# A change to a kernel

A Trainium2 kernel in raw Bass for eight cores. Each change is traced through the code before it is run; then its result is given, and at the end why.

## The inputs

From the reference program:

~~~python
D_MODEL = 1024
BATCH = 1
SEQ = 512
DEPTH = 2
DEC_BATCH = 8
DEC_SEQ = 4
PAST_LEN = 4096
PAGE_SIZE = 128
N_EVEN = (DEPTH + 1) // 2
N_ODD = DEPTH // 2
D_A = D_MODEL // 2
CONV_W = 31
D_B = D_MODEL // 2
POOL_WINDOWS = (2, 4, 8, 16)
N_POOL_GROUPS = len(POOL_WINDOWS)
POOL_G = D_B // N_POOL_GROUPS
MAX_WIN = max(POOL_WINDOWS)
D_C = D_MODEL
H_C = 8
DH_C = D_C // H_C
CHUNK = 128
D_FF = 4 * D_MODEL
N_MOD = 6
EPS = 1e-6
kernel_name = "hybrid_conv_pool_gmlp_decoder_step"
_drawn_inputs = setup_inputs
def setup_inputs(seed: int = 0) -> dict:
    key = jax.random.key(seed)
    ks = iter(jax.random.split(key, 40))
    f32 = jnp.float32
    nrm = lambda shape, s: jax.random.normal(next(ks), shape, f32) * s
    gain = lambda shape: 1.0 + nrm(shape, 0.1)
    return {
        "x_prompt": nrm((BATCH, SEQ, D_MODEL), 1.0),
        "x_sample": nrm((DEC_BATCH, DEC_SEQ, D_MODEL), 1.0),
        "c_prompt": nrm((BATCH, D_MODEL), 1.0),
        "c_sample": nrm((DEC_BATCH, D_MODEL), 1.0),
        "state_conv": nrm((N_EVEN, DEC_BATCH, CONV_W - 1, D_A), 0.5),
        "state_pool": nrm((N_EVEN, DEC_BATCH, MAX_WIN - 1, D_B), 1.0),
        "w_ada": nrm((DEPTH, D_MODEL, N_MOD * D_MODEL), 0.5 * D_MODEL ** -0.5),
        "b_ada": nrm((DEPTH, N_MOD * D_MODEL), 0.1),
        "g_mix": gain((DEPTH, D_MODEL)),
        "g_ffn": gain((DEPTH, D_MODEL)),
        "w_in_ab": nrm((N_EVEN, D_MODEL, 2 * D_A + D_B), D_MODEL ** -0.5),
        "w_dw": nrm((N_EVEN, CONV_W, D_A), CONV_W ** -0.5),
        "b_dw": nrm((N_EVEN, D_A), 0.02),
        "g_conv_ln": gain((N_EVEN, D_A)),
        "b_conv_ln": nrm((N_EVEN, D_A), 0.02),
        "w_pool": nrm((N_EVEN, N_POOL_GROUPS, POOL_G, POOL_G), POOL_G ** -0.5),
        "s_pool": gain((N_EVEN, D_B)),
        "w_out_ab": nrm((N_EVEN, D_A + D_B, D_MODEL), (D_A + D_B) ** -0.5),
        "w_in_c": nrm((N_ODD, D_MODEL, 2 * D_C), D_MODEL ** -0.5),
        "g_v_ln": gain((N_ODD, D_C)),
        "b_v_ln": nrm((N_ODD, D_C), 0.02),
        "w_spatial": nrm((N_ODD, H_C, CHUNK, CHUNK), CHUNK ** -0.5),
        "b_spatial": gain((N_ODD, H_C, CHUNK)),
        "w_out_c": nrm((N_ODD, D_C, D_MODEL), D_C ** -0.5),
        "w_ffn1": nrm((DEPTH, D_MODEL, D_FF), D_MODEL ** -0.5),
        "w_ffn2": nrm((DEPTH, D_FF, D_MODEL), D_FF ** -0.5),
        "g_final": gain((D_MODEL,)),
    }
def setup_inputs(seed=0):
    import zlib
    import numpy as np
    out = dict(_drawn_inputs(seed))
    spreads = {}
    factors = {'b_dw': 8.0, 'g_conv_ln': 3.177, 'b_conv_ln': 23.103, 'b_v_ln': 2.96, 's_pool': 2.822}
    for name, (base, spread) in spreads.items():
        noise = np.random.default_rng([zlib.crc32(name.encode()), seed]).standard_normal(out[name].shape)
        drawn = base * np.exp(spread * noise) if base else spread * noise
        out[name] = __import__('jax').numpy.asarray(drawn.astype(out[name].dtype))
    for name, factor in factors.items():
        out[name] = (out[name] * factor).astype(out[name].dtype)
    return out
~~~

## The kernel

This version passes the check below. Parts that the changes do not touch are left out, as marked.

~~~python
from contextlib import ExitStack
import numpy as np
import concourse.bass as bass
from concourse import mybir
ALU = mybir.AluOpType
ACT = mybir.ActivationFunctionType
F32 = mybir.dt.float32
F32R = mybir.dt.float32r
CORES = 8
P = 128
D = 1024
KT = D // P
# ... lines 13 to 15 left out
CORE_OF = [ROLES.index(role) for role in range(CORES)]
SEQS = BATCH_S // (CORES - PROMPT_CORES)
DA = D // 2
AT = DA // P
TAPS = 31
HIST = TAPS - 1
# ... lines 22 to 28 stand in the diff
EPS = 1e-6
NMOD = 6
SH1, SC1, GT1, SH2, SC2, GT2 = range(NMOD)
KINDS = {SH1: 0, SC1: 1, SH2: 2, SC2: 3}
HALO = 32
SPLIT = 32
CONDS = 32
# ... lines 36 to 39 left out
LIVE = ((0, 0, SEQ_S), (FILLER, SEQ_S, SECOND), (1, SECOND, USED), (FILLER, USED, P))
GROUPS = 4
GW = D // GROUPS
BANK = 512
BLOCK = 2 * D
PITCH = BLOCK + 64
# ... lines 46 to 51 stand in the diff
POOL_DIAGS, ACT_DIAGS = 2 * D // P, 8
CONV_STEPS = DVE_TILES * TAPS + 1
OUT_AB_ORDER = (2, 3, 0, 1)
V_GMIX, V_GFFN = 0, 2 * KT
V_BADA = 4 * KT
V_BDW = V_BADA + 2 * len(KINDS) * KT
V_WDW = V_BDW + AT
V_GCLN = V_WDW + TAPS * AT
V_BCLN, V_SPOOL = V_GCLN + AT, V_GCLN + 2 * AT
# ... lines 61 to 66 left out
C_MASK, C_MASK_HALO = C_BAND_HALO + AT * REACH, C_BAND_HALO + AT * REACH + 1
# ... lines 68 to 70 left out
N_X, N_HALO, N_CONV, N_FFN0, N_ODD, N_V, N_FFN1, N_FINAL = range(8)
class Own:
    def __init__(self, eng, sem):
        self.eng, self.sem, self.n = eng, sem, 0
    def step(self, instruction):
        instruction.then_inc(self.sem, 1)
        self.n += 1
    def after(self):
        self.eng.wait_ge(self.sem, self.n)
def transposed_behind(order):
    return {order.index(("ffn2", layer, q, 0)) - 3: q for layer in (order[0][1],) for q in range(QUARTERS)}
def ffn_order(layer):
    steps = [("ffn1", 0), ("ffn1", 1), ("ffn2", 0), ("ffn1", 2), ("ffn2", 1), ("ffn1", 3), ("ffn2", 2), ("ffn2", 3)]
    return [(name, layer, q, c) for name, q in steps for c in range(4)]
def stream_order():
    def ada(layer, *kinds):
        return [("ada", layer, i, c) for i in kinds for c in range(4)]
    def four(name):
        return [(name, c) for c in range(4)]
    gate0, gate1, shift1, ffn0 = ada(0, GT1), ada(1, GT1), ada(1, SH1), ffn_order(0)
    late = [("late", c) for c in range(LATE)]
    out_ab = [("out_ab", c) for c in OUT_AB_ORDER]
# ... lines 93 to 99 stand in the diff
SPLIT_OF = {ORDER[n]: s for s, n in enumerate(SPLITS)}
BY_BANK = (("out_ab", OUT_AB_ORDER[-1]), ("out_c", 3), *[("ffn2", layer, QUARTERS - 1, 3) for layer in range(2)])
def psum_uses():
    uses = [(("ada", 0, SC1), "F1"), (("xt", N_X, 0), "T0"), (("xt", N_X, 1), "T1"), (("ada", 0, SH1), "Y"),
            ("halo_t", "F0"),
            ("in_ab", "F0"), ("in_ab_halo", "Y"), ("in_pool", "F1"),
# ... lines 106 to 109 left out
            (("xt", N_FFN0, 0), "T0"), (("xt", N_FFN0, 1), "T1"), (("gate", 0, GT2), "Y")]
    def ffn(layer):
        f, t = (lambda q: (("f", layer, q), f"F{q % 2}")), (lambda q: [(("ft", layer, q, b), f"T{b}") for b in range(2)])
        return [f(0), f(1), *t(0), (("ffn", layer), "Y"), f(2), *t(1), f(3), *t(2), *t(3)]
    uses += ffn(0)
    uses += [("g_v", "F1"), (("ada", 1, SC1), "F0"), ("b_v", "F1"), (("xt", N_ODD, 0), "T0"), (("xt", N_ODD, 1), "T1"),
# ... lines 116 to 123 stand in the diff
    for name, region in uses:
        of[name] = (region, count.get(region, 0))
        count[region] = count.get(region, 0) + 1
    return of
USE_OF = psum_uses()
def last_block(name):
    if name == "out_ab":
        return BLOCK_OF[(name, OUT_AB_ORDER[-1])]
    if name in ("in_ab", "in_v", "in_u", "out_c"):
        return BLOCK_OF[(name, 3)]
    if name == "in_ab_halo":
# ... lines 135 to 142 stand in the diff
        return BLOCK_OF[("ffn1", *name[1:], 3)]
    if name[0] == "ffn":
        return BLOCK_OF[("ffn2", name[1], QUARTERS - 1, 3)]
    return None
def full_counts():
    count, of = {}, {}
# ... lines 149 to 154 left out
PIECES = [(N_X, 0), (N_X, 1), ("mix", "pooled"), ("mix", "convolved"), (N_FFN0, 0), (N_FFN0, 1),
          *[("ft", 0, q, b) for q in range(QUARTERS) for b in range(2)], (N_ODD, 0), (N_ODD, 1), ("yt", 0), ("yt", 1),
          (N_FFN1, 0), (N_FFN1, 1), *[("ft", 1, q, b) for q in range(QUARTERS) for b in range(2)]]
PIECE_OF = {name: n for n, name in enumerate(PIECES)}
MADE_OF = {name: n for n, name in enumerate([name for name in PIECES if name[0] == "mix" or
                                             name[0] in (N_X, N_FFN0, N_ODD, N_FFN1)])}
ADDED_OF = {n: i for i, n in enumerate((N_FFN0, N_ODD, N_FFN1, N_FINAL))}
# ... lines 162 to 167 stand in the diff
    with ctx:
        def sb(name, shape, dt=F32, where=ctx):
            return where.enter_context(nc.sbuf_tensor(name, shape, dt))
        def sem(name):
            return ctx.enter_context(nc.semaphore(name))
        raw = sb("raw", [P, RING, BLOCK])
# ... lines 174 to 176 left out
        xn = sb("xn", [P, D])
# ... lines 178 to 181 left out
        gate_rows = sb("gate_rows", [P, 2, GW])
        gate_bias = sb("gate_bias", [P, 4, GW])
# ... lines 184 to 189 left out
        sel = sb("sel", [P, P])
        band = sb("band", [P, AT, P])
        cT = sb("cT", [P, KT, CONDS])
# ... lines 193 to 195 left out
        stat = sb("stat", [P, 8, 20])
        ones = sb("ones", [1, P])
        eps = sb("eps", [P, 1])
# ... lines 199 to 214 left out
        rows = broad[0:1, :, :]
# ... lines 216 to 221 left out
        g_v, b_v, g_final = [broad[:, i, :] for i in range(3)]
        psum = ctx.enter_context(nc.psum_tensor("psum", [P, 8, BANK], F32))
        region = {"F0": psum[:, 0:2, :], "F1": psum[:, 2:4, :], "T0": psum[:, 4:5, :], "T1": psum[:, 5:6, :],
                  "Y": psum[:, 6:8, :]}
        late_gates = psum[:, 2:6, :]
        raw_full = [sem(f"raw_full{i}") for i in range(RING)]
        psum_full = {n: sem(f"psum_full_{n}") for n in region}
        psum_free = {n: sem(f"psum_free_{n}") for n in region}
        block_used, hi_ready = sem("block_used"), sem("hi_ready")
# ... lines 231 to 236 left out
        dve_step, act_step, pool_step = sem("dve_step"), sem("act_step"), sem("pool_step")
# ... lines 238 to 241 left out
        late_full, late_rows, late_gate = sem("late_full"), sem("late_rows"), sem("late_gate")
        late_second, sum_copied = sem("late_second"), sem("sum_copied")
        halo_made, half_used, x_added = sem("halo_made"), sem("half_used"), sem("x_added")
        scaled = sem("scaled")
        added_ready, rstd_ready = sem("added_ready"), sem("rstd_ready")
# ... lines 247 to 253 left out
        out_ready = [sem(f"out_ready{b}") for b in range(2)]
        y_stored, state_stored, v_stored = sem("y_stored"), sem("state_stored"), sem("v_stored")
        def at(name):
            return region[USE_OF[name][0]]
        def full(eng, name):
# ... lines 259 to 261 left out
            else:
                eng.wait_ge(block_used, n + 1)
        def raw_landed(eng, n):
            eng.wait_ge(raw_full[n % RING], 16 * (n // RING + 1))
        def parts_ready(eng, s, half):
            eng.wait_ge(lo_ready, 2 * s + half + 1)
        def freed(name):
            return psum_free[USE_OF[name][0]]
        def wide(ap):
            return ap.rearrange("p b n -> p (b n)")
        block = ctx.enter_context(nc.Block())
        @block.sync
        def _(sp):
            def slot_free(n):
# ... lines 276 to 281 stand in the diff
                    sp.wait_ge(block_used, before + 1)
            def stream(lo, hi):
                for n in range(lo, hi):
                    slot_free(n)
                    sp.dma_start(raw[:, n % RING, :], I["stream"][n, :, 0:BLOCK]).then_inc(raw_full[n % RING], 16)
            sp.dma_start(early[:, :], I["early"]).then_inc(early_loaded, 16)
            stream(0, 1)
            sp.dma_start(x[:, :], I["x"]).then_inc(x_loaded, 16)
            stream(1, 2)
            sp.dma_start(x_halo[:, :], I["x_halo"]).then_inc(halo_loaded, 16)
            stream(2, RING)
            sp.dma_start(slot[:, :], I["slot"]).then_inc(slot_loaded, 16)
            sp.wait_ge(zeroed, 2)
            sp.dma_start(hist[0:LOADED, :], I["hist"]).then_inc(hist_loaded, 16)
            stream(RING, RING + 3)
            for g in range(GROUPS):
                sp.dma_start(gate_bias[32 * g:32 * g + COND, :, :], I["gate_bias"][g]).then_inc(bias_loaded, 16)
            sp.dma_start(w_pool[:, :, :], I["w_pool"]).then_inc(pool_w_loaded, 16)
            sp.dma_start(rows[:, :, :], I["rows"]).then_inc(rows_loaded, 16)
            stream(RING + 3, 2 * RING)
            sp.dma_start(ws_t[:, :, :], I["ws_t"]).then_inc(ws_loaded, 16)
# ... lines 303 to 313 stand in the diff
        @block.gpsimd
        def _(pool):
            g = nc.gpsimd
            own = Own(pool, pool_step)
            def kept(dst, keys, base, by_row, fill):
                own.after()
                return g.affine_select(out=dst, in_=dst, compare_op=ALU.is_ge, fill=fill, base=base, pattern=keys,
                                       channel_multiplier=by_row)
            def late_constants():
                own.step(g.memset(sel[:, :], 0.0))
                for i in range(GROUPS):
                    row = 32 * i
# ... lines 326 to 348 left out
            g.memset(cT[:, :, :], 0.0).then_inc(const_ready, 1)
            g.memset(eps[:, :], EPS).then_inc(const_ready, 1)
# ... lines 351 to 355 left out
            g.memset(gate_bias[:, :, :], 0.0).then_inc(zeroed, 1)
# ... lines 357 to 366 left out
            pool.wait_ge(tok_ready, 4)
            g.dma_start(O["state"][0:LOADED, :], hist[0:LOADED, :]).then_inc(state_stored, 16)
            g.dma_start(O["state"][LOADED:LOADED + TAIL, :], hist[P - TAIL:P, :]).then_inc(state_stored, 16)
            g.dma_start(O["state_halo"], hist_halo[:, :, :]).then_inc(state_stored, 16)
            pool.wait_ge(ws_loaded, 16)
            g.affine_select(out=ws_t[:, :, :], in_=ws_t[:, :, :], compare_op=ALU.is_ge, fill=0.0, base=0,
# ... lines 373 to 378 stand in the diff
                r_name, n = USE_OF[name]
                if n:
                    pe.wait_ge(psum_free[r_name], n)
                return region[r_name]
            def give(name, mm):
                mm.then_inc(psum_full[USE_OF[name][0]], 1)
            def piece_ready(name):
                pe.wait_ge(piece_lo, PIECE_OF[name] + 1)
            def transposes(name, src, rows_in):
                out = take(name)
                for i, ap in enumerate(src):
                    mm = nc.tensor.transpose(out[0:ap.shape[1], 0, i * rows_in:(i + 1) * rows_in], ap,
# ... lines 391 to 396 left out
            def broadcast(name, i):
                out = take(name)
                for b in range(2):
                    mm = nc.tensor.matmul(out[:, b, :], ones[:, :], rows[:, i, b * BANK:(b + 1) * BANK], start=True, stop=True)
                give(name, mm)
            def ada(layer, i, lo=0, hi=4):
                out = take(("ada", layer, i)) if lo == 0 else at(("ada", layer, i))
                for c in range(lo, hi):
                    n = BLOCK_OF[("ada", layer, i, c)]
                    raw_landed(pe, n)
                    for kk in range(2):
                        k = 2 * c + kk
# ... lines 409 to 415 stand in the diff
                out = take(("gate", layer, i))
                pe.wait_ge(gate_rows_ready, n + 1)
                for grp in (0, 2, 1, 3):
                    if grp == 1:
                        pe.wait_ge(gate_half, n + 1)
                    part = slice(32 * grp, 32 * grp + 32)
                    mm = nc.tensor.matmul(out[:, grp // 2, grp % 2 * GW:(grp % 2 + 1) * GW], sel[part, :],
                                          gate_rows[part, n % 2, :], start=True, stop=True, skip_group_check=True)
                    if grp == 2:
                        mm.then_inc(gate_half, 1)
                give(("gate", layer, i), mm)
            def late_ada():
# ... lines 428 to 469 stand in the diff
                for half in range(2):
                    parts_ready(pe, s, half)
                    n = (2 * s + half) % HALVES
                    w = (w_hi[:, n, :], w_lo[:, n, :])
                    for piece in range(2):
                        b, kk = (half, piece) if by_bank else (piece, half) if banks == 2 else (0, 2 * half + piece)
                        for i, (a, c) in enumerate(((0, 0), (0, 1), (1, 0))):
                            mm = nc.tensor.matmul(out[:, b, :], act[a][:, k0 + kk, :], w[c][:, piece * BANK:(piece + 1) * BANK],
                                                  start=(first and kk == 0 and i == 0),
                                                  stop=(last and kk == 4 // banks - 1 and i == 2), skip_group_check=True)
                    if half == 0:
                        mm.then_inc(half_used, 1)
                    elif signal:
                        mm.then_inc(block_used, 1)
            def halo_product(name, out, k0, parts, first, last):
# ... lines 485 to 487 left out
                for kk in range(kts):
                    for grp in range(GROUPS):
                        mm = nc.tensor.matmul(out[32 * grp:32 * grp + 32, 0:parts * P], h_halo[:, k0 + kk, :], w[:, kk, grp],
                                              start=(first and kk == 0), stop=(last and kk == kts - 1), skip_group_check=True)
                mm.then_inc(block_used, 1)
# ... lines 493 to 498 left out
            def ffn(layer, norm):
# ... lines 500 to 502 left out
                for n, (name, _, q, c) in enumerate(order):
# ... lines 504 to 509 left out
                    else:
# ... lines 511 to 514 left out
                        parts = (h_hi, h_lo) if q == QUARTERS - 1 else (ft_hi, ft_lo)
# ... lines 516 to 518 left out
                    if n in behind:
                        q = behind[n]
                        pe.wait_ge(square_ready, layer * QUARTERS + q + 1)
                        for b in range(2):
                            parts = [r[:, q % 2, k * P:(k + 1) * P] for k in range(4 * b, 4 * b + 4)]
# ... lines 524 to 550 left out
            def convolve(lo, hi):
                for tap in range(lo, hi):
                    first = HALO - HIST + tap
                    for bank, tile, matrix, n, ready, used in (
# ... lines 555 to 559 left out
                        if tap < TAPS - 1:
                            mm.then_inc(used, 1)
# ... lines 562 to 568 left out
            for i in range(AT):
# ... lines 570 to 572 left out
                mm = nc.tensor.matmul(out[:, 0, i * P:i * P + REACH], hist_halo[:, 1, :],
                                      slot[:, C_BAND_HALO + i * REACH:C_BAND_HALO + (i + 1) * REACH], start=False, stop=True,
                                      skip_group_check=True)
# ... lines 576 to 580 left out
            for i in range(AT):
                mm = nc.tensor.matmul(out[:, 0, i * P:(i + 1) * P], w_pool[:, i, :], d[:, i, :], start=True, stop=True,
                                      skip_group_check=True)
# ... lines 584 to 592 left out
            for bank in range(2):
                for j in range(AT):
                    mm = nc.tensor.transpose(out_n[:, bank, j * P:(j + 1) * P], conv_n[:, j * P:(j + 1) * P], ident)
# ... lines 596 to 630 left out
            for i in range(HEADS):
                mm = nc.tensor.matmul(out[:, i // 4, i % 4 * P:(i % 4 + 1) * P], ws_t[:, i, :], v[:, i * P:(i + 1) * P],
                                      start=True, stop=True, skip_group_check=True)
            give("spatial", mm)
            gate(1, GT1, 2)
            ada(1, SH2, 0, 3)
            pe.wait_ge(y_ready, 1)
            for b in range(2):
                transposes(("yt", b), [u[:, k * P:(k + 1) * P] for k in range(4 * b, 4 * b + 4)], P)
            ada(1, SH2, 3, 4)
# ... lines 641 to 647 stand in the diff
        @block.scalar
        def _(act):
            own = Own(act, act_step)
            sc = nc.scalar
            def half_hi(name, half):
                n, s = BLOCK_OF[name], SPLIT_OF[name]
                if s >= 2 and half == 0:
                    act.wait_ge(half_used, s - 1)
                elif s >= 2:
                    act.wait_ge(block_used, SPLITS[s - 2] + 1)
# ... lines 658 to 669 left out
            def std(norm):
                rows_in = HALO if norm == N_HALO else P
                act.wait_ge(var_ready, STD_OF[norm] + 1)
                sc.activation(stat[0:rows_in, norm, 15:16], stat[0:rows_in, norm, 14:15], ACT.Sqrt,
                              bias=eps[0:rows_in, :]).then_inc(std_ready, 1)
            def added_std(n, norm):
                act.wait_ge(x_added, 2 * n + 2)
                own.step(sc.activation(xn[:, :], x[:, :], ACT.Square, accum_out=stat[:, norm, 14:15]))
                own.after()
                sc.activation(stat[:, norm, 15:16], stat[:, norm, 14:15], ACT.Sqrt, scale=1.0 / D, bias=eps[:, :])\
                    .then_inc(added_ready, 1)
            def made_hi(dst, src, name):
                if name in MADE_OF:
                    act.wait_ge(piece_made, MADE_OF[name] + 1)
                sc.activation(dst, src, ACT.Copy).then_inc(piece_hi, 1)
# ... lines 685 to 691 left out
            def copy_out(dst, name, signal=None):
                full(act, name)
                sc.activation(dst, wide(at(name)), ACT.Copy).then_inc(freed(name), 1)
# ... lines 695 to 697 left out
            def diagonals(lo, hi):
                for tap in range(lo, hi):
# ... lines 700 to 702 left out
                    sc.activation(diag[:, tap % ACT_DIAGS, :], ident, ACT.Copy, scale=vec[:, w:w + 1]).then_inc(diag_ready, 1)
            def ffn(layer):
                order = ffn_order(layer)
                behind = transposed_behind(order)
                for n in range(len(order)):
# ... lines 708 to 711 left out
                    if name == "ffn1" and c == 3:
                        f = ("f", layer, q)
                        full(act, f)
                        if layer or q >= 2:
                            before = (layer, q - 2) if q >= 2 else (layer - 1, q + 2)
                            act.wait_ge(psum_full["T1"], FULL_OF[("ft", *before, 1)])
                        elif q == 0:
                            act.wait_ge(state_stored, 16 * 3)
                        sc.activation(r[:, q % 2, :], wide(at(f)), ACT.Relu).then_inc(relu_ready, 1)
                        act.wait_ge(relu_ready, layer * QUARTERS + q + 1)
                        act.sem_inc(freed(f), 1)
                        sc.activation(r[:, q % 2, :], r[:, q % 2, :], ACT.Square).then_inc(square_ready, 1)
# ... lines 724 to 726 left out
            sc.activation(c_sig[:, :, :], c_rows[:, :, :], ACT.Sigmoid).then_inc(c_sigmoid, 1)
# ... lines 728 to 738 left out
            sc.activation(sig[:, :], at("in_ab")[:, 1, :], ACT.Sigmoid).then_inc(sig_ready, 1)
            sc.activation(sig_halo[:, :], at("in_ab_halo")[:, 0, P:2 * P], ACT.Sigmoid).then_inc(sig_ready, 1)
# ... lines 741 to 747 left out
            sc.activation(a_ext[:, :, 0:HALO], at("a_halo_t")[:, 0, 0:AT * HALO].rearrange("p (j t) -> p j t", j=AT),
                          ACT.Copy).then_inc(a_ready, 1)
# ... lines 750 to 754 left out
            sc.activation(d[:, :, :], at("pool_d")[:, 0, :].rearrange("p (j t) -> p j t", j=AT), ACT.Copy).then_inc(d_ready, 1)
# ... lines 756 to 759 left out
            for i in range(AT):
                own.step(sc.activation(h[:, AT + i, :], at("pool_mix")[:, 0, i * P:(i + 1) * P], ACT.Copy,
                                       scale=vec[:, V_SPOOL + i:V_SPOOL + i + 1]))
# ... lines 763 to 772 left out
            for j in range(AT):
                sc.activation(affine_sig[:, j, :], at("conv_n")[:, 0, j * P:(j + 1) * P], ACT.Sigmoid,
                              bias=vec[:, V_BCLN + j:V_BCLN + j + 1], scale=vec[:, V_GCLN + j:V_GCLN + j + 1])\
# ... lines 776 to 801 left out
            sc.activation(u[:, :], wide(at("in_u")), ACT.Copy).then_inc(u_ready, 1)
# ... lines 803 to 810 left out
            norm_pieces_hi(N_FFN1, 1)
            half_hi(("ffn1", 1, 0, 0), 1)
            ffn_hi(1, 1, AHEAD)
            ffn(1)
            sum_ = wide(at(("ffn", 1)))
            act.wait_ge(half_used, SPLIT_OF[ORDER[last_block(("ffn", 1))]] + 1)
# ... lines 817 to 837 stand in the diff
            dv = nc.vector
            def half_lo(name, half):
                n, s = BLOCK_OF[name], SPLIT_OF[name]
                dve.wait_ge(hi_ready, 2 * s + half + 1)
                buf = (2 * s + half) % HALVES
                dv.tensor_tensor(w_lo[:, buf, :], raw[:, n % RING, half * D:(half + 1) * D],
# ... lines 844 to 858 left out
            def mean_square(norm, rows_in=P):
                joined(norm, 2, rows_in)
                mean, var, out = [stat[0:rows_in, norm, i:i + 1] for i in (12, 13, 14)]
                dv.scalar_tensor_tensor(out, mean, mean, var, ALU.mult, ALU.add).then_inc(var_ready, 1)
            def variance(norm, halves):
                moments(norm, halves)
                joined(norm, len(halves))
                dv.tensor_copy(stat[:, norm, 14:15], stat[:, norm, 13:14]).then_inc(var_ready, 1)
            def inverse_root(norm, rows_in=P):
                if norm in ADDED_OF:
                    dve.wait_ge(added_ready, ADDED_OF[norm] + 1)
# ... lines 870 to 874 left out
            def normalise(norm, dst, src, rows_in=P):
                dv.tensor_scalar(dst, src, inverse_root(norm, rows_in), None, ALU.mult).then_inc(xn_ready, 1)
            def modulation(layer, i):
                name, kind = ("ada", layer, i), KINDS[i]
                full(dve, name)
                own.after()
                dv.transpose(mod_t.rearrange("p k c -> p (k c)"), at(name)[:, 0, 0:GW]).then_inc(freed(name), 1)
# ... lines 882 to 884 left out
                bias = one.unsqueeze(2).broadcast_to([P, KT, 2])
# ... lines 886 to 894 left out
            def gate(layer, i, n):
                name = ("ada", layer, i)
                full(dve, name)
                dv.tensor_tensor(gate_rows[:, n % 2, :], at(name)[:, 0, 0:GW], gate_bias[:, n, :], ALU.add)\
                  .then_inc(gate_rows_ready, 1)
                dve.wait_ge(gate_rows_ready, n + 1)
                dve.sem_inc(freed(name), 1)
            def modulated(layer, norm, sh, sc):
                own.after()
                shift, scale = mod[:, layer, KINDS[sh]], mod[:, layer, KINDS[sc]]
                for b in range(2):
                    ks, name = slice(4 * b, 4 * b + 4), ("xt", norm, b)
                    full(dve, name)
                    for c, lo, hi in ((0, 0, SPLIT), (1, SPLIT, P)):
                        src = at(name)[:, 0, :].rearrange("p (k t) -> p k t", t=P)[:, :, lo:hi]
# ... lines 910 to 918 left out
            def piece(dst_lo, src, dst_hi, name):
                dve.wait_ge(piece_hi, PIECE_OF[name] + 1)
                return dv.tensor_tensor(dst_lo, src, dst_hi.bitcast(F32), ALU.subtract).then_inc(piece_lo, 1)
# ... lines 922 to 932 left out
            def add(cols):
                dv.tensor_tensor(x[:, cols], x[:, cols], xn[:, cols], ALU.add).then_inc(x_added, 1)
            def gated_add(name, n):
# ... lines 936 to 938 left out
                def product(cols):
                    out = wide(at(name))
                    own.step(dv.tensor_tensor(xn[:, cols], out[:, cols], gates[:, n % 2, cols], ALU.mult))
                product(FIRST)
                own.after()
                add(FIRST)
                full(dve, name)
                product(SECOND_BANK)
                own.after()
# ... lines 948 to 971 stand in the diff
            def ffn(layer):
                order = ffn_order(layer)
                behind = transposed_behind(order)
                for n in range(len(order)):
                    if n in behind:
                        q = behind[n]
                        lo, hi = (h_lo, h_hi) if q == QUARTERS - 1 else (ft_lo, ft_hi)
# ... lines 979 to 985 left out
            dv.tensor_tensor(cT[:, :, 0:COND], c_rows[:, :, :], c_sig[:, :, :], ALU.mult).then_inc(c_silu, 1)
# ... lines 987 to 998 left out
            for b in range(2):
                ks, name = slice(4 * b, 4 * b + 4), ("xt", N_X, b)
                full(dve, name)
                for c, lo, hi in sides:
                    scale = mod[:, 0, KINDS[SC1], ks, c:c + 1].broadcast_to([P, 4, hi - lo])
# ... lines 1004 to 1007 left out
            shift, scale = [mod[:, 0, KINDS[i], :, 0:1].broadcast_to([P, KT, HALO]) for i in (SH1, SC1)]
            full(dve, "halo_t")
            dv.tensor_tensor(h_halo[:, :, :], at("halo_t")[:, 0, 0:KT * HALO].rearrange("p (k t) -> p k t", k=KT), scale,
                             ALU.mult).then_inc(freed("halo_t"), 1)
            modulation(0, SH1)
            own.after()
            for b in range(2):
                ks = slice(4 * b, 4 * b + 4)
                for c, lo, hi in LIVE:
                    late = mod[:, 0, KINDS[SH1], ks, c:c + 1].broadcast_to([P, 4, hi - lo])
# ... lines 1018 to 1021 left out
            dv.tensor_tensor(h_halo[:, :, :], h_halo[:, :, :], shift, ALU.add).then_inc(halo_made, 1)
# ... lines 1023 to 1031 left out
            parts = ((hist[:, 0:DA], hist[:, DA:D], slot[:, C_MASK:C_MASK + 1], sig, "in_ab", DA),
                     (hist_halo[:, 0, :], hist_halo[:, 1, :], slot[:, C_MASK_HALO:C_MASK_HALO + 1], sig_halo, "in_ab_halo", P))
            for i, (past, _, mask, sigmoid, name, cols) in enumerate(parts):
                dve.wait_ge(sig_ready, i + 1)
                dv.tensor_tensor(sigmoid[:, :], at(name)[:, 0, 0:cols], sigmoid[:, :], ALU.mult).then_inc(freed(name), 1)
                dve.wait_ge(freed(name), USE_OF[name][1] + 1)
                dv.scalar_tensor_tensor(past, sigmoid[:, :], mask, past, ALU.mult, ALU.add).then_inc(tok_ready, 1)
# ... lines 1039 to 1056 left out
            for i, (_, past, mask, _, _, cols) in enumerate(parts):
                dv.scalar_tensor_tensor(past, at("in_pool")[:, i, 0:cols], mask, past, ALU.mult, ALU.add).then_inc(tok_ready, 1)
# ... lines 1059 to 1065 left out
            dv.tensor_tensor(acc[:, DVE_TILES:, :], at("conv_pe")[:, :, 0:P], bias, ALU.add).then_inc(conv_step, 1)
# ... lines 1067 to 1071 left out
            dv.tensor_scalar(conv_n[:, :], at("conv_t")[:, 0, :], stat[:, N_CONV, 12:13], inverse_root(N_CONV),
                             ALU.subtract, ALU.mult).then_inc(xn_ready, 1)
# ... lines 1074 to 1077 left out
            for j in range(AT):
                gain, bias = vec[:, V_GCLN + j:V_GCLN + j + 1], vec[:, V_BCLN + j:V_BCLN + j + 1]
# ... lines 1080 to 1083 left out
            dv.tensor_tensor(h[:, 0:AT, :], affine[:, :, :], affine_sig[:, :, :], ALU.mult).then_inc(piece_made, 1)
# ... lines 1085 to 1088 left out
            dve.wait_ge(bias_loaded, 16 * GROUPS)
# ... lines 1090 to 1114 left out
            dv.tensor_tensor(v[:, :], v[:, :], b_v, ALU.add).then_inc(v_ready, 1)
            full(dve, "spatial")
            dve.wait_ge(u_ready, 1)
            for i in range(HEADS):
                cols = slice(i * P, (i + 1) * P)
# ... lines 1120 to 1124 left out
            psum_pieces_lo(h_lo, h_hi, [("yt", 0), ("yt", 1)])
            four_lo("out_c")
            modulation(1, SH2)
            gated_add("out_c", 2)
            normalise(N_FFN1, xn[:, :], x[:, :])
            modulation(1, SC2)
# ... lines 1131 to 1147 stand in the diff
           "rows": [1, 3, D], "hist": [LOADED, D],
           "gate_bias": [GROUPS, COND, 4, GW], "w_pool": [P, AT, P], "ws_t": [P, HEADS, P]}
    outs = {"y": [P, D], "state": [LOADED + TAIL, D], "state_halo": [P, 2, P], "v": [LOADED, D]}
    I = {n: nc.dram_tensor(f"in_{n}", s, F32, kind="ExternalInput").ap() for n, s in ins.items()}
# ... lines 1152 to 1172 stand in the diff
        b = w["w_in_ab"][0][ROWS * c:ROWS * (c + 1), 0:D]
    elif kind == "in_pool":
        return w["w_in_ab"][0][4 * P * c:4 * P * (c + 1), D:].reshape(4, P, DA).transpose(1, 0, 2).reshape(P, BLOCK)
    elif kind == "in_v":
        b = w["w_in_c"][0][ROWS * c:ROWS * (c + 1), D:]
    elif kind == "in_u":
        b = w["w_in_c"][0][ROWS * c:ROWS * (c + 1), 0:D]
    elif kind == "ffn1":
        _, layer, q, _ = name
        b = w["w_ffn1"][layer][ROWS * c:ROWS * (c + 1), q * D:(q + 1) * D]
    elif kind == "ffn2":
        _, layer, q, _ = name
# ... lines 1185 to 1193 left out
def slot_constants(core):
    s = np.zeros((P, C_ALL), np.float32)
    for g, w in enumerate(WINDOWS):
        for t in range(REACH):
            count = min(w, t + 1) if core == 0 else w
# ... lines 1199 to 1211 left out
def kernel(**inputs):
# ... lines 1213 to 1215 left out
    stream = np.zeros((len(ORDER), P, PITCH), f32)
    for n, name in enumerate(ORDER):
        stream[n, :, 0:BLOCK] = weight_block(w, name)
    b_ada = w["b_ada"].reshape(2, NMOD, D)
    vec = np.ascontiguousarray(np.concatenate(
        [by_channel(w["g_mix"]), by_channel(w["g_ffn"]),
# ... lines 1222 to 1228 stand in the diff
    b_spatial = w["b_spatial"][0].T
    maps = []
    for core in ROLES:
        x, x_halo = np.zeros((P, D), f32), np.zeros((HALO, D), f32)
        c_rows, live = np.zeros((COND, D), f32), float(core < PROMPT_CORES)
        rows_bias = np.ascontiguousarray(gate_bias)
# ... lines 1235 to 1273 left out
        for at in (0, SECOND):
# ... lines 1275 to 1281 left out
~~~

## The check

Each version is built for the chip and then run in the instruction-level simulator with its race detector on. The run must end, and the outputs must be finite and agree with the reference within bounds. A version can fail by a data race, a semaphore race, a deadlock, NaN or inf, wrong values, a read of memory that it has not written, or a refusal by the build. The simulator fills memory that was never written with NaN and refuses most reads of bytes that still belong to an earlier tile.

## Change 1, to the kernel above

~~~diff
--- before.py
+++ after.py
@@ -22,7 +22,11 @@
 PHIST = 15
 WINDOWS = (2, 4, 8, 16)
 REACH = max(WINDOWS)
-LATE = 3
+LATE = 4
+LATE_COLS = ((0, 512), (512, 256), (768, 256))
+LATE_AT = (0, 128, 192)
+LATE_LAST = 6
+Y_SPLIT = 640
 FF = 4 * D
 QUARTERS = FF // D
 HEADS = 8
@@ -46,6 +50,7 @@
 ROWS = 2 * P
 RING = 11
 AHEAD = 3
+THIN_FROM, UNDER_WAY = 24, 3
 HALVES = 4
 DVE_TILES = AT - 2
 POOL_TILE, ACT_TILE = AT - 2, AT - 1
@@ -93,7 +98,7 @@
     return [*ada(0, SC1, SH1), *four("in_ab"), ("in_pool", 0), ("in_pool", 1), *ada(0, SH2, SC2), *gate0[:1],
             *out_ab[:2], *gate0[1:], *out_ab[2:], *ada(0, GT2), *shift1[:2], *ffn0[:2], *shift1[2:], *ffn0[2:],
             *ada(1, SC1), *gate1[:2], *four("in_v")[:2], *gate1[2:], *four("in_v")[2:], *four("in_u"), *ada(1, SH2),
-            *four("out_c"), *ada(1, SC2), *ada(1, GT2)[:1], *ffn_order(1), *late]
+            *four("out_c"), *ada(1, SC2), *ffn_order(1), *late]
 ORDER = stream_order()
 BLOCK_OF = {name: n for n, name in enumerate(ORDER)}
 SPLITS = [n for n, name in enumerate(ORDER) if name[0] not in ("ada", "late")]
@@ -116,8 +121,7 @@
              ("g_final", "Y"), (("ada", 1, GT1), "F1"),
              ("in_v", "F0"), ("in_u", "F1"), ("spatial", "F0"), (("gate", 1, GT1), "Y"), (("ada", 1, SH2), "F1"),
              (("yt", 0), "T0"), (("yt", 1), "T1"), ("out_c", "Y"),
-             (("ada", 1, SC2), "F0"), (("xt", N_FFN1, 0), "T0"), (("xt", N_FFN1, 1), "T1"),
-             (("ada", 1, GT2), "F1")]
+             (("ada", 1, SC2), "F0"), (("xt", N_FFN1, 0), "T0"), (("xt", N_FFN1, 1), "T1")]
     uses += ffn(1)
     uses += [("late", "F0"), ("late_gate", "F1"), ("late_gate_2", "T0"), ("late_gate_3", "T1")]
     count, of = {}, {}
@@ -135,8 +139,6 @@
         return BLOCK_OF[("in_ab", 3)]
     if name == "in_pool":
         return BLOCK_OF[("in_pool", 1)]
-    if name == ("ada", 1, GT2):
-        return BLOCK_OF[(*name, 0)]
     if name[0] == "ada":
         return BLOCK_OF[(*name, 3)]
     if name[0] == "f":
@@ -162,6 +164,7 @@
 STD_OF = {n: i for i, n in enumerate((N_X, N_HALO, N_CONV, N_V))}
 FIRST, SECOND_BANK = slice(0, BANK), slice(BANK, D)
 GATED = ("out_ab", ("ffn", 0), "out_c", ("ffn", 1))
+LAST_ADDED = 2 * (len(GATED) - 1) + len(LATE_COLS)
 XN_OF = {n: i for i, n in enumerate((N_X, N_HALO, N_CONV, N_FFN0, N_ODD, N_FFN1))}
 def decoder_step(nc, I, O):
     ctx = ExitStack()
@@ -276,6 +279,8 @@
                 before = n - RING
                 if before < 0:
                     return
+                if n >= THIN_FROM:
+                    raw_landed(sp, n - UNDER_WAY)
                 if ORDER[before] in SPLIT_OF and ORDER[before][0] not in ("in_ab", "in_pool"):
                     parts_ready(sp, SPLIT_OF[ORDER[before]], 1)
                 else:
@@ -303,11 +308,11 @@
             stream(2 * RING, len(ORDER) - 1)
             n = len(ORDER) - 1
             slot_free(n)
-            for half, landed in enumerate((raw_full[n % RING], late_second)):
-                cols = slice(half * D, (half + 1) * D)
-                sp.dma_start(raw[:, n % RING, cols], I["stream"][n, :, cols]).then_inc(landed, 16)
+            rest = LATE_LAST * LATE_COLS[-1][1]
+            sp.dma_start(raw[:, n % RING, 0:rest], I["stream"][n, :, 0:rest]).then_inc(raw_full[n % RING], 16)
+            sp.dma_start(raw[:, n % RING, rest:], I["stream"][n, :, rest:BLOCK]).then_inc(late_second, 16)
             sp.wait_ge(out_ready[0], 1)
-            sp.dma_start(O["y"][:, FIRST], xn[:, FIRST]).then_inc(y_stored, 16)
+            sp.dma_start(O["y"][:, 0:Y_SPLIT], xn[:, 0:Y_SPLIT]).then_inc(y_stored, 16)
             sp.wait_ge(y_stored, 16 * 2)
             sp.wait_ge(state_stored, 16 * 3)
             sp.wait_ge(v_stored, 16)
@@ -373,6 +378,8 @@
                             pattern=[[0, HEADS], [1, P]], channel_multiplier=-1).then_inc(ws_masked, 1)
             pool.wait_ge(v_ready, 1)
             g.dma_start(O["v"], v[0:LOADED, :]).then_inc(v_stored, 16)
+            pool.wait_ge(x_added, LAST_ADDED - 2)
+            g.tensor_tensor(u[:, FIRST], x[:, FIRST], g_final[:, FIRST], ALU.mult).then_inc(scaled, 1)
         @block.tensor
         def _(pe):
             def take(name):
@@ -409,7 +416,7 @@
                         for grp in range(GROUPS):
                             src = kk * D + grp * GW
                             mm = nc.tensor.matmul(out[32 * grp:32 * grp + 32, 0, 0:GW], cT[:, k, :],
-                                                  raw[:, n % RING, src:src + GW], start=(k == 0), stop=(k == KT - 1 or (layer, i, k) == (1, GT2, 1)),
+                                                  raw[:, n % RING, src:src + GW], start=(k == 0), stop=(k == KT - 1),
                                                   skip_group_check=True)
                     mm.then_inc(block_used, 1)
             def gate(layer, i, n):
@@ -428,42 +435,41 @@
                 out = take("late")
                 for name in ("late_gate", "late_gate_2", "late_gate_3"):
                     take(name)
-                def rows(n, k, half, src, width, first=False):
+                def rows(n, part, first, count):
+                    width = LATE_COLS[part][1]
+                    at_ = LATE_AT[part] if part == 2 else 0
+                    each = width // GROUPS
+                    for kk in range(count):
+                        k = first + kk
+                        for grp in range(GROUPS):
+                            src = (k * width + grp * each) % BLOCK
+                            mm = nc.tensor.matmul(out[32 * grp:32 * grp + 32, part % 2, at_:at_ + each], cT[:, k, :],
+                                                  raw[:, n % RING, src:src + each], start=(k == 0), stop=(k == KT - 1),
+                                                  skip_group_check=True)
+                    return mm
+                def spread(part):
+                    each, at_ = LATE_COLS[part][1] // GROUPS, LATE_AT[part]
+                    pe.wait_ge(late_rows, part + 1)
                     for grp in range(GROUPS):
-                        at_ = src + grp * width
-                        mm = nc.tensor.matmul(out[32 * grp:32 * grp + 32, half, 0:P], cT[:, k, :],
-                                              raw[:, n % RING, at_:at_ + P], start=first, stop=(k == KT - 1),
-                                              skip_group_check=True)
-                    return mm
-                def spread(half):
-                    pe.wait_ge(late_rows, half + 1)
-                    for grp in range(GROUPS):
-                        part = slice(32 * grp, 32 * grp + 32)
-                        mm = nc.tensor.matmul(late_gates[:, grp, half * P:(half + 1) * P], sel[part, :],
-                                              gate_rows[part, 1, half * P:(half + 1) * P], start=True, stop=True,
+                        row = slice(32 * grp, 32 * grp + 32)
+                        mm = nc.tensor.matmul(late_gates[:, grp, at_:at_ + each], sel[row, :],
+                                              gate_rows[row, 1, at_:at_ + each], start=True, stop=True,
                                               skip_group_check=True)
                     mm.then_inc(late_gate, 1)
-                n = BLOCK_OF[("late", 0)]
-                raw_landed(pe, n)
-                for kk in range(2):
-                    for half in range(2):
-                        mm = rows(n, 2 + kk, half, kk * D + half * P, GW, kk == 0)
-                mm.then_inc(block_used, 1)
-                n = BLOCK_OF[("late", 1)]
-                raw_landed(pe, n)
-                for kk in range(4):
-                    mm = rows(n, 4 + kk, 0, kk * BANK, P)
+                first = BLOCK_OF[("late", 0)]
+                for c in range(2):
+                    raw_landed(pe, first + c)
+                    mm = rows(first + c, 0, 4 * c, 4)
                 mm.then_inc(late_full, 1)
-                n = BLOCK_OF[("late", 2)]
-                raw_landed(pe, n)
-                for kk in range(2):
-                    rows(n, 4 + kk, 1, kk * BANK, P)
                 spread(0)
+                raw_landed(pe, first + 2)
+                rows(first + 2, 1, 0, KT).then_inc(late_full, 1)
+                spread(1)
+                raw_landed(pe, first + 3)
+                rows(first + 3, 2, 0, LATE_LAST)
                 pe.wait_ge(late_second, 16)
-                for kk in range(2, 4):
-                    mm = rows(n, 4 + kk, 1, kk * BANK, P)
-                mm.then_inc(late_full, 1)
-                spread(1)
+                rows(first + 3, 2, LATE_LAST, KT - LATE_LAST).then_inc(late_full, 1)
+                spread(2)
             def product(name, out, k0, act, first, last, signal=True):
                 s, by_bank = SPLIT_OF[name], name in BY_BANK
                 banks = out.shape[1]
@@ -641,7 +647,6 @@
             piece_ready(("yt", 1))
             projection("out_c", (h_hi, h_lo))
             ada(1, SC2)
-            ada(1, GT2, 0, 1)
             norm_transposes(N_FFN1, xn)
             ffn(1, N_FFN1)
             late_ada()
@@ -817,21 +822,22 @@
             sc.activation(xn[:, FIRST], sum_[:, FIRST], ACT.Copy).then_inc(sum_copied, 1)
             full(act, ("ffn", 1))
             sc.activation(xn[:, SECOND_BANK], sum_[:, SECOND_BANK], ACT.Copy).then_inc(sum_copied, 1)
-            squares, with_eps = [stat[:, N_FINAL, i:i + 1] for i in (14, 17)], stat[:, N_FINAL, 18:19]
-            for b in range(2):
-                act.wait_ge(x_added, 2 * len(GATED) - 1 + b)
-                cols = slice(b * BANK, (b + 1) * BANK)
-                own.step(sc.activation(xn[:, cols], x[:, cols], ACT.Square, scale=D ** -0.5, accum_out=squares[b]))
-                own.after()
-                if b == 0:
-                    own.step(sc.activation(with_eps, squares[0], ACT.Identity, bias=eps[:, :]))
-            own.after()
-            sc.activation(stat[:, N_FINAL, 15:16], squares[1], ACT.Sqrt, bias=with_eps).then_inc(added_ready, 1)
+            squares = [stat[:, N_FINAL, i:i + 1] for i in (12, 13, 14)]
+            bias = eps[:, :]
+            for part, (lo, width) in enumerate(LATE_COLS):
+                act.wait_ge(x_added, LAST_ADDED - 2 + part)
+                cols = slice(lo, lo + width)
+                own.step(sc.activation(xn[:, cols], x[:, cols], ACT.Square, scale=D ** -0.5, accum_out=squares[part]))
+                own.after()
+                if part < 2:
+                    own.step(sc.activation(stat[:, N_FINAL, 17 + part:18 + part], squares[part], ACT.Identity, bias=bias))
+                    bias = stat[:, N_FINAL, 17 + part:18 + part]
+                    own.after()
+            sc.activation(stat[:, N_FINAL, 15:16], squares[2], ACT.Sqrt, bias=bias).then_inc(added_ready, 1)
             act.wait_ge(rstd_ready, 1)
-            act.wait_ge(scaled, 1)
-            sc.activation(xn[:, SECOND_BANK], u[:, SECOND_BANK], ACT.Copy, scale=stat[:, N_FINAL, 16:17]).then_inc(out_ready[1], 1)
+            sc.activation(xn[:, Y_SPLIT:], u[:, Y_SPLIT:], ACT.Copy, scale=stat[:, N_FINAL, 16:17]).then_inc(out_ready[1], 1)
             act.wait_ge(out_ready[1], 1)
-            act.dma_start(O["y"][:, SECOND_BANK], xn[:, SECOND_BANK]).then_inc(y_stored, 16)
+            act.dma_start(O["y"][:, Y_SPLIT:], xn[:, Y_SPLIT:]).then_inc(y_stored, 16)
         @block.vector
         def _(dve):
             own = Own(dve, dve_step)
@@ -948,24 +954,23 @@
                 add(SECOND_BANK)
                 dve.sem_inc(freed(name), 1)
             def late_gated_add():
-                def rows(half):
-                    cols = slice(half * P, (half + 1) * P)
-                    dve.wait_ge(late_full, half + 1)
-                    dv.tensor_tensor(gate_rows[:, 1, cols], at("late")[:, half, 0:P], gate_rows[:, 1, cols], ALU.add)\
-                      .then_inc(late_rows, 1)
-                def product(half, cols):
-                    dve.wait_ge(sum_copied, half + 1)
-                    dve.wait_ge(late_gate, half + 1)
-                    own.step(dv.tensor_tensor(xn[:, cols].rearrange("p (g n) -> p g n", g=GROUPS),
-                                              late_gates[:, :, half * P:(half + 1) * P],
+                def rows(part):
+                    cols = slice(LATE_AT[part], LATE_AT[part] + LATE_COLS[part][1] // GROUPS)
+                    src = at("late")[:, part % 2, cols if part == 2 else slice(0, cols.stop - cols.start)]
+                    dve.wait_ge(late_full, part + 1)
+                    dv.tensor_tensor(gate_rows[:, 1, cols], src, gate_bias[:, 3, cols], ALU.add).then_inc(late_rows, 1)
+                def product(part):
+                    lo, width = LATE_COLS[part]
+                    cols, each = slice(lo, lo + width), slice(LATE_AT[part], LATE_AT[part] + width // GROUPS)
+                    dve.wait_ge(sum_copied, 1 if lo < BANK else 2)
+                    dve.wait_ge(late_gate, part + 1)
+                    own.step(dv.tensor_tensor(xn[:, cols].rearrange("p (g n) -> p g n", g=GROUPS), late_gates[:, :, each],
                                               xn[:, cols].rearrange("p (g n) -> p g n", g=GROUPS), ALU.mult))
                     own.after()
-                rows(0)
-                product(0, FIRST)
-                rows(1)
-                add(FIRST)
-                product(1, SECOND_BANK)
-                add(SECOND_BANK)
+                    add(cols)
+                for part in range(len(LATE_COLS)):
+                    rows(part)
+                    product(part)
             def ffn_lo(layer, lo, hi):
                 for name in ffn_order(layer)[lo:hi]:
                     weights_lo(name)
@@ -1131,17 +1136,16 @@
             modulated(1, N_FFN1, SH2, SC2)
             norm_pieces_lo(N_FFN1)
             ffn_lo(1, 0, 1)
-            gate(1, GT2, 3)
             ffn_lo(1, 1, AHEAD)
             ffn(1)
             late_gated_add()
-            dve.wait_ge(x_added, 2 * len(GATED))
+            dve.wait_ge(x_added, LAST_ADDED)
             dve.wait_ge(v_stored, 16)
-            dv.tensor_tensor(u[:, SECOND_BANK], x[:, SECOND_BANK], g_final[:, SECOND_BANK], ALU.mult).then_inc(scaled, 1)
+            own.step(dv.tensor_tensor(u[:, SECOND_BANK], x[:, SECOND_BANK], g_final[:, SECOND_BANK], ALU.mult))
             rstd = inverse_root(N_FINAL)
             dve.sem_inc(rstd_ready, 1)
-            dv.scalar_tensor_tensor(xn[:, FIRST], x[:, FIRST], rstd, g_final[:, FIRST], ALU.mult, ALU.mult)\
-              .then_inc(out_ready[0], 1)
+            dve.wait_ge(scaled, 1)
+            dv.tensor_scalar(xn[:, 0:Y_SPLIT], u[:, 0:Y_SPLIT], rstd, None, ALU.mult).then_inc(out_ready[0], 1)
 def build_program():
     nc = bass.Bass("TRN2", target_bir_lowering=False)
     ins = {"stream": [len(ORDER), P, PITCH], "early": [P, E_ALL], "x": [P, D], "x_halo": [HALO, D], "slot": [P, C_ALL],
@@ -1152,21 +1156,19 @@
     O = {n: nc.dram_tensor(f"out_{n}", s, F32, kind="ExternalOutput").ap() for n, s in outs.items()}
     decoder_step(nc, I, O)
     return nc
-def halves_by_group(a):
-    return a.reshape(*a.shape[:-1], 2, GROUPS, P).swapaxes(-3, -2).reshape(*a.shape[:-1], D)
+def by_late_group(a):
+    parts = [a[..., lo:lo + width].reshape(*a.shape[:-1], GROUPS, width // GROUPS) for lo, width in LATE_COLS]
+    return np.concatenate(parts, axis=-1).reshape(a.shape)
 def weight_block(w, name):
     kind, c = name[0], name[-1]
-    if kind == "late" and c:
-        b = w["w_ada"][1][D // 2:, GT2 * D:(GT2 + 1) * D][:, (c - 1) * BANK:c * BANK]
-        return b.reshape(4, P, BANK).transpose(1, 0, 2).reshape(P, BLOCK)
     if kind == "late":
-        b = halves_by_group(w["w_ada"][1][ROWS:2 * ROWS, GT2 * D:(GT2 + 1) * D])
-        return b.reshape(2, P, D).transpose(1, 0, 2).reshape(P, BLOCK)
+        gate = w["w_ada"][1][:, GT2 * D:(GT2 + 1) * D]
+        lo, width = LATE_COLS[max(c - 1, 0)]
+        b = gate[4 * P * c if c < 2 else 0:4 * P * (c + 1) if c < 2 else D, lo:lo + width]
+        return b.reshape(BLOCK // width, P, width).transpose(1, 0, 2).reshape(P, BLOCK)
     if kind == "ada":
         _, layer, i, _ = name
         b = w["w_ada"][layer][ROWS * c:ROWS * (c + 1), i * D:(i + 1) * D]
-        if (layer, i) == (1, GT2):
-            b = halves_by_group(b)
         if i in KINDS:
             b = b.reshape(ROWS, KT, GROUPS, 32).transpose(0, 2, 1, 3).reshape(ROWS, D)
     elif kind == "in_ab":
@@ -1222,7 +1224,7 @@
          *[by_channel(b_ada[layer, i]) for layer in range(2) for i in KINDS],
          *[by_channel(w[n][0]) for n in ("b_dw", "w_dw", "g_conv_ln", "b_conv_ln", "s_pool")]], axis=1))
     rows = np.ascontiguousarray(np.stack([w["g_v_ln"][0], w["b_v_ln"][0], w["g_final"]]).reshape(1, 3, D))
-    bias = np.stack([*b_ada[0, [GT1, GT2]], b_ada[1, GT1], halves_by_group(b_ada[1, GT2])]).reshape(4, GROUPS, GW)
+    bias = np.stack([*b_ada[0, [GT1, GT2]], b_ada[1, GT1], by_late_group(b_ada[1, GT2])]).reshape(4, GROUPS, GW)
     gate_bias = np.repeat(bias.transpose(1, 0, 2)[:, None], COND, axis=1)
     w_pool = np.ascontiguousarray(w["w_pool"][0].transpose(1, 0, 2))
     spatial = w["w_spatial"][0].transpose(2, 0, 1)
~~~

### Trace

1. The hunks in order.
- Constants: LATE 3→4, LATE_COLS, LATE_AT, LATE_LAST, Y_SPLIT, THIN_FROM, UNDER_WAY.
- ORDER, `psum_uses` and `last_block` lose ("ada",1,GT2), a use of F1.
- LAST_ADDED is added.
- SP: `slot_free` gains a wait; the last stream block splits at column 1536; y splits at 640.
- Pool: a new `tensor_tensor` writes u[:, FIRST] and increments `scaled`.
- PE: `late_ada` is rewritten over banks 0-5; the early partial `ada` call is removed.
- ACT: three squares in stat columns 12-14 and 17-18; the wait on `scaled` is removed.
- DVE: `late_gated_add` has three parts, `gate(1, GT2, 3)` is removed, and the tail changes.
- Host: `by_late_group` and `weight_block` change.

2. Can the SP wait hang? At n=24, `raw_landed(sp, 21)` waits for raw_full[10] ≥ 32. Block 21 was issued three trips earlier on this queue, and its next user of slot 10 is block 32, not yet issued. The last block waits likewise on the block three back. Each target is a DMA already sent, and one DMA per slot is in flight. No cycle forms.

3. Counts after the removed block. One ORDER entry, one PE `block_used` increment, one F1 use and one `freed` increment on DVE leave together. The next F1 user, ("f",1,1), now waits for the free made by `modulation(1, SH2)`. SPLITS never contained ada blocks. The removed `block_used` on late 0 matters only to a wait beyond the ffn2 blocks; `slot_free` looks eleven blocks back, and with four late blocks that lands in ffn1 and ffn2. `gate_rows_ready` was last waited for at n+1=4 inside the removed call, and waits for n ≤ 2 keep their counts.

4. Do the layouts agree? For c=0 and c=1, `weight_block` takes rows 0:512 and 512:1024 of columns 0:512, as 4×512 per partition. PE reads src=(k*512+grp*128)%2048: k=0 gives 0, k=3 grp 3 gives 1920, k=4 wraps to 0 in block 1. For c=2 and c=3 all 1024 rows stand as 8×256; src=k*256+grp*64, last 1792+192=1984, ending at 2048. The final block splits at 6*256=1536, exactly where k=6 starts. k=0..5 wait for raw_full, k=6 and 7 for `late_second` ≥ 16. The bias from `by_late_group` gives group g its 128, 64 and 64 values at 0, 128 and 192, which are LATE_AT. Values agree.

5. PSUM accumulation. Part 0 goes to bank 0 columns 0:128, part 1 to bank 1 columns 0:64, part 2 to bank 0 columns 192:256. Part 2's `start=(k == 0)` clears bank 0's written bits on each quadrant; the Trainium skill (PSUM page) says the data stays and only later adding matmuls are affected. Part 0's group ended at k=7, so nothing accumulates there afterwards. DVE reads part 2 at `cols`=192:256 of bank 0 and part 1 at 0:64 of bank 1, which matches.

6. Can PE write bank 0 for part 2 while DVE reads part 0? `spread(0)` waits for `late_rows` ≥ 1, which is completion of that read; `spread(1)` waits for 2. Part 2 comes later. Bank 1 is read by rows(1) after `late_full` 2, while PE stands at `spread(1)`. Closed for both banks.

7. Banks 2-5. `spread(1)` rewrites the banks that product(0) reads. It needs `late_rows` ≥ 2, from rows(1), which DVE issues after product(0) and its `own.after()`. `spread(2)` needs rows(2), issued after product(1)'s `own.after()`. In each spread, row group grp goes to its own bank 2+grp, so different row tiles never share a bank. The initial `take` calls wait for F1, T0 and T1 to be free. Closed.

8. gate_rows[:, 1, :]. It is formerly preloaded with bias; now each part reads `gate_bias[:, 3, cols]`, zeroed by Pool and loaded by four DMAs, with DVE's `bias_loaded` wait much earlier. The three column ranges cover 0:256. The previous reader is PE's gate with n=1, whose result DVE has since consumed. Operands are one PSUM and one SBUF: legal.

9. x_added. Three earlier gated adds give 6, and LAST_ADDED is 6+3=9. ACT waits for 7, 8, 9 on columns 0:512, 512:768, 768:1024. Square part 0 overwrites xn[:, 0:512] after add 7 has read it; DVE product(1) touches only 512:768. Parts 1 and 2 of the product wait for `sum_copied` 2. ACT makes both copies before its squares, so DVE is not starved.

10. Variance. eps+sq0 goes to column 17, +sq1 to column 18, then Sqrt(sq2+column 18). Each link has `own.after()` before its reader. The scale D**-0.5 gives the mean square. Columns lie within 20.

11. Pool's new operation. u, x and g_final are SBUF. x[:, FIRST] is final at x_added 7 and later only read. The old readers of u, PE's yt transposes, finished before out_c and so before 7. Does u share bytes with v, whose store Pool does not await while DVE does? ACT fills u from in_u while v is still needed by the spatial matmul, so they are separate.

12. ACT without the `scaled` wait. It reads only u[:, 640:], written by DVE. That write is an `own.step`, before `inverse_root` and the `rstd_ready` increment. The body of `inverse_root` is left out in part; the following DVE instruction takes rstd as a pointer scalar, which the Trainium skill (Vector page) says needs a semaphore, so a wait on the own counter is expected there, and that counter now includes the u write. The printed lines do not contradict this, but do not show it.

13. The DVE tail. u[0:512] comes from Pool behind `scaled` ≥ 1; u[512:640] from DVE itself under the same own wait. xn[:, 0:640] is overwritten after `added_ready`, which follows every square. ACT writes 640: only. y DMAs wait for out_ready[0] and [1] and add up to 32.

14. Forecast. No count, layout, bank order or operand is found broken. The riskiest new access is ACT reading u[:, 640:] with `scaled` removed; it is covered by `own.step` before `inverse_root` and `dve.sem_inc(rstd_ready, 1)`. The residual risk is the hidden body of `inverse_root` and u's storage. A pass is expected.

Verdict before the run: it passes the check (chance of passing: 85 in 100).

### Result

The version passed the check.

## Why change 1 passed

A near version failed with a data race:

~~~text
PsumBankConflict: PSUM bank conflict (core 0): DVE READ(psum) and the earlier PE WRITE(psum) both use PSUM bank 2, partitions 0-31, and nothing orders them: the earlier instruction is PE instruction #1746 and engine DVE is only synchronized with PE instructions through #1745.
Prior Instruction I-2643 :  PE Matmult out=[dt.float32@psum_set+1152:[[4096, 128], [1, 64]]] in=[dt.float32@gate_rows_set+384:[[512, 32], [1, 64]], dt.float32@sel_set:[[128, 32], [1, 128]]] start_tensor_calc=True stop_tensor_calc=True tile_size=(32, 128) tile_position=(0, 0) 
[cut]
~~~

From that version to this one:

~~~diff
--- before.py
+++ after.py
@@ -51,4 +51,5 @@
 RING = 11
 AHEAD = 3
+THIN_FROM, UNDER_WAY = 24, 3
 HALVES = 4
 DVE_TILES = AT - 2
@@ -279,4 +280,6 @@
                 if before < 0:
                     return
+                if n >= THIN_FROM:
+                    raw_landed(sp, n - UNDER_WAY)
                 if ORDER[before] in SPLIT_OF and ORDER[before][0] not in ("in_ab", "in_pool"):
                     parts_ready(sp, SPLIT_OF[ORDER[before]], 1)
@@ -459,7 +462,7 @@
                     mm = rows(first + c, 0, 4 * c, 4)
                 mm.then_inc(late_full, 1)
+                spread(0)
                 raw_landed(pe, first + 2)
                 rows(first + 2, 1, 0, KT).then_inc(late_full, 1)
-                spread(0)
                 spread(1)
                 raw_landed(pe, first + 3)
@@ -966,10 +969,7 @@
                     own.after()
                     add(cols)
-                rows(0)
-                rows(1)
-                product(0)
-                rows(2)
-                product(1)
-                product(2)
+                for part in range(len(LATE_COLS)):
+                    rows(part)
+                    product(part)
             def ffn_lo(layer, lo, hi):
                 for name in ffn_order(layer)[lo:hi]:
~~~

The tightest place is the reuse of banks 2 to 5 by the three `spread` calls. `spread(1)` writes columns 128:192 of each bank while `product(0)` may still be reading columns 0:128 of the same banks. Disjoint columns do not help: the PSUM page states that two engines on one bank and quadrant collide at any address.

The passing code orders them through `pe.wait_ge(late_rows, part + 1)`. `spread(1)` needs `late_rows` at 2, which `rows(1)` raises. The loop `rows(part)` then `product(part)` puts `rows(1)` behind `product(0)` and its `own.after()`, so the read has completed. `spread(2)` is held the same way by `rows(2)` behind `product(1)`.

The near version ran `rows(0)`, `rows(1)`, `product(0)`. `late_rows` could reach 2 before `product(0)` read, so the same wait protected nothing. Its message fits: output offset 1152 is 2*512+128, and `gate_rows_set+384` is 256+128, so #1746 is the group 0 matmul of `spread(1)`. DVE is synchronized only through #1745, the last matmul of `spread(0)` by the near code's order, which is what `late_gate` at 1 gives. The message as printed does not name the DVE read, but it can only be `product(0)`: in this part of the code only the products read bank 2, and `product(1)` would first wait for `late_gate` at 2, past #1746.

PE's earlier `spread(0)` is not the safeguard: with the new DVE order, the old PE order is also ordered (not run).

The trace in hindsight. The forecast was right. Step 7 decided it: it placed `rows(1)` after `product(0)` and its `own.after()`, exactly what the near version lacks. One statement is inexact on recount: step 8 says that `gate_rows[:, 1, :]` was formerly preloaded with bias, but the removed `gate(1, GT2, 3)` stored the bias plus the partial product of k = 0 and 1, which the new part 0, 1 and 2 matmuls now compute themselves from k = 0. Its conclusion still holds. Step 14 ranks the ACT read of `u[:, 640:]` as riskiest, although the near failure lay in step 7's banks.

Step 12 rested on the left-out body of `inverse_root`, and step 11 on the left-out declaration of `u`. The pass settles for the simulator that neither gives a reported race or wrong values; it settles nothing about the chip.

To carry over. When late products are split into parts that share PSUM banks, check that the counter releasing the next matmul into a bank is raised after the other engine's last read of that bank, even where the columns differ.
